# A change to a kernel

A Trainium2 kernel in Tile for eight cores. Each change is traced through the code before it is run; then its result is given, and at the end why.

## The inputs

From the reference program:

~~~python
D_MODEL = 2048
BATCH = 1
SEQ = 256
DEPTH = 1
HEAD_DIM = 128
A_HEADS = 8
DIL_PATTERNS = ((128, 1), (512, 4), (2048, 16))
B_Q_HEADS = 8
B_KV_HEADS = 2
GRID_W = 64
ROPE_THETA = 10000.0
Q_BLOCK = 128
NORM_EPS = 1e-6
PEER_HEADS = 8
PEER_N_KEYS = 128
PEER_N_EXPERTS = PEER_N_KEYS * PEER_N_KEYS
PEER_QUERY_DIM = 256
PEER_TOPK = 16
TOKEN_BLOCK = 128
A_WIDTH = A_HEADS * HEAD_DIM
B_Q_WIDTH = B_Q_HEADS * HEAD_DIM
B_KV_WIDTH = B_KV_HEADS * HEAD_DIM
MIX_WIDTH = A_WIDTH + B_Q_WIDTH
IN_COLS = 3 * A_WIDTH + B_Q_WIDTH + 2 * B_KV_WIDTH
kernel_name = "hybrid_dilated_gqa_peer_encoder"
_drawn_inputs = setup_float32
def setup_float32(seed: int = 0) -> dict:
    key = jax.random.key(0)
    ks = jax.random.split(key, 12)
    f32 = jnp.float32
    x = jax.random.normal(ks[0], (BATCH, SEQ, D_MODEL), f32)
    norm1_g = 1.0 + 0.02 * jax.random.normal(ks[1], (DEPTH, D_MODEL), f32)
    w_in = jax.random.normal(ks[2], (DEPTH, D_MODEL, IN_COLS), f32) * D_MODEL ** -0.5
    q_norm_g = 1.0 + 0.02 * jax.random.normal(ks[3], (DEPTH, HEAD_DIM), f32)
    k_norm_g = 1.0 + 0.02 * jax.random.normal(ks[4], (DEPTH, HEAD_DIM), f32)
    w_out = jax.random.normal(ks[5], (DEPTH, MIX_WIDTH, D_MODEL), f32) * MIX_WIDTH ** -0.5
    norm2_g = 1.0 + 0.02 * jax.random.normal(ks[6], (DEPTH, D_MODEL), f32)
    peer_w_query = jax.random.normal(ks[7], (DEPTH, D_MODEL, PEER_HEADS * PEER_QUERY_DIM), f32) * D_MODEL ** -0.5
    peer_sub_keys = jax.random.normal(ks[8], (DEPTH, PEER_HEADS, 2, PEER_N_KEYS, PEER_QUERY_DIM // 2), f32) * (PEER_QUERY_DIM // 2) ** -0.5
    peer_u = jax.random.normal(ks[9], (DEPTH, PEER_N_EXPERTS, D_MODEL), f32) * D_MODEL ** -0.5
    peer_v = jax.random.normal(ks[10], (DEPTH, PEER_N_EXPERTS, D_MODEL), f32) * PEER_HEADS ** -0.5
    final_norm_g = 1.0 + 0.02 * jax.random.normal(ks[11], (D_MODEL,), f32)
    return {"x": x, "norm1_g": norm1_g, "w_in": w_in, "q_norm_g": q_norm_g,
            "k_norm_g": k_norm_g, "w_out": w_out, "norm2_g": norm2_g,
            "peer_w_query": peer_w_query, "peer_sub_keys": peer_sub_keys,
            "peer_u": peer_u, "peer_v": peer_v, "final_norm_g": final_norm_g}
def setup_float32(seed=0):
    import zlib
    import numpy as np
    out = dict(_drawn_inputs(seed))
    spreads = {}
    factors = {'norm1_g': 3.409,
     'q_norm_g': 7.441,
     'k_norm_g': 8.0,
     'final_norm_g': 8.462,
     'norm2_g': 7.006}
    for name, (base, spread) in spreads.items():
        noise = np.random.default_rng([zlib.crc32(name.encode()), seed]).standard_normal(out[name].shape)
        drawn = base * np.exp(spread * noise) if base else spread * noise
        out[name] = __import__('jax').numpy.asarray(drawn.astype(out[name].dtype))
    for name, factor in factors.items():
        out[name] = (out[name] * factor).astype(out[name].dtype)
    return out
def setup_inputs():
    return {k: jnp.asarray(v).astype(jnp.bfloat16) for k, v in setup_float32(0).items()}
~~~

## The kernel

This version passes the check below. Parts that the changes do not touch are left out, as marked.

~~~python
import math
import ml_dtypes
import numpy as np
import concourse.bass as bass
from concourse import mybir
BF = mybir.dt.bfloat16
F32 = mybir.dt.float32
I32 = mybir.dt.int32
U32 = mybir.dt.uint32
FR = mybir.dt.float32r
A = mybir.AluOpType
AF = mybir.ActivationFunctionType
AX = mybir.AxisListType
G = [list(range(8))]
KB = 1024
EPS = 1e-6
SC = 128 ** -0.5
def input_shard_spec():
    return {
        "peer_u": (None, ("core_a", "core_b", "hbm"), None),
        "peer_v": (None, ("core_a", "core_b", "hbm"), None),
    }
def _consts():
    i = np.arange(128)
    ident = np.eye(128)
    iota = np.tile(i[None, :], (128, 1))
# ... lines 27 to 47 left out
    codes = np.tile(np.array(codes, dtype=np.int32)[None, :], (128, 1))
    return cb, rope, np.ascontiguousarray(bias), np.ascontiguousarray(codes)
SEG = ((0, 1, 16), (1, 2, 8), (2, 4, 5), (4, 8, 3), (8, 16, 1))
MAN = {mybir.EngineType.PE, mybir.EngineType.DVE, mybir.EngineType.Activation}
NC = sum((b - a) * n for a, b, n in SEG)
def exchange(tc, out, in_, stream=None, **kw):
    with tc.collective(replica_groups=G, shared_outs=[out], sems=1, stream=stream) as cc:
        (r,) = cc.sems
        n = cc.remote_dma_broadcast_einops(out, in_, remote_sem=r, **kw)
        cc.wait_inc(r, n, acquire=[out])
def kernel(tc, ins, outs):
# ... lines 59 to 66 left out
    with tc.sbuf_pool(name="big", bufs=1) as big, tc.sbuf_pool(name="sm", bufs=1) as sm, tc.psum_pool(name="ps", bufs=8) as pp:
        def ps(shape=(128, 512), dt=F32):
            return pp.tile(list(shape), dt, name="ps", tag="ps")
        def at(kb, shape, dt, name):
            return big.tile(list(shape), dt, name=name, offset=int(kb * KB))
        def st(shape, dt, name):
            return sm.tile(list(shape), dt, name=name)
        UT = [at(4 * i, [128, 8, 128, 2], BF, f"ut{i}") for i in range(16)]
        xt = [at(128 + 4 * t, [128, 2048], BF, f"x{t}") for t in range(2)]
        xhi = at(136, [128, 16, 256], BF, "xhi")
        xf = at(112, [128, 16, 256], FR, "xf")
        wkq = at(100, [128, 16, 192], FR, "wkq")
        wkf = at(92, [128, 16, 128], FR, "wkf")
        wqf = at(84, [128, 16, 128], FR, "wqf")
        wkv = at(62, [128, 16, 64], BF, "wkv")
        wqb = at(58, [128, 16, 128], BF, "wqb")
        wka = at(54, [128, 16, 128], BF, "wka")
        wqa = at(50, [128, 16, 128], BF, "wqa")
        wva = at(46, [128, 16, 128], BF, "wva")
        rope = at(44, [128, 2, 2, 128], F32, "rope")
        gq = at(37, [128, 128], BF, "gq")
        gk = at(37.25, [128, 128], BF, "gk")
        tq = at(40, [128, 2, 2, 128], F32, "tq")
        tk = at(38, [128, 2, 2, 128], F32, "tk")
        kvs = at(37.5, [128, 2, 64], F32, "kvs")
        kvr = at(33, [128, 8, 2, 64], F32, "kvr")
# ... lines 93 to 100 left out
        g1n = st([16, 128], BF, "g1n")
        g2c = st([128, 2], BF, "g2c")
        codes = st([128, NC], I32, "codes")
        def dep(x, y, sync=True):
            c = mybir.DependencyClass.Sync if sync else mybir.DependencyClass.NoSync
            tc.add_manual_dep(x.ins, y.ins.name, mybir.DependencyInfo(c, mybir.DependencyReason.DATA), reason="order")
        cbv = cb_d[:].rearrange("p (a b) -> p a b", a=7)
        nc.scalar.dma_start(out=cb[:, 0:1], in_=cbv[:, 0:1])
        nc.scalar.dma_start(out=g1n[:], in_=ins["norm1_g"][0].rearrange("(k p) -> k p", p=128))
        wi = ins["w_in"][0].rearrange("(k p) c -> p k c", p=128)
        kvc = 4096 + (pid // 4) * 128 + ((pid % 4) // 2) * 256 + (pid % 2) * 64
        for h in range(2):
            for t in range(2):
                nc.sync.dma_start(out=xt[t][:, 1024 * h:1024 * h + 1024], in_=ins["x"][0, 128 * t:128 * t + 128, 1024 * h:1024 * h + 1024])
            for k in range(2 * h, 2 * h + 2):
                nc.sync.dma_start(out=wkv[:, 4 * k:4 * k + 4], in_=wi[:, 4 * k:4 * k + 4, bass.ds(kvc, 64)])
        def load_w(w, c0):
            for h in range(4):
                nc.sync.dma_start(out=w[:, 4 * h:4 * h + 4], in_=wi[:, 4 * h:4 * h + 4, bass.ds(pid * 128 + c0, 128)])
        load_w(wqb, 3072)
        load_w(wka, 1024)
        nc.sync.dma_start(out=rope[:], in_=rope_d[:].rearrange("p (a b c) -> p a b c", a=2, b=2))
        nc.sync.dma_start(out=gq[:], in_=ins["q_norm_g"][0].partition_broadcast(128))
        nc.sync.dma_start(out=gk[:], in_=ins["k_norm_g"][0].partition_broadcast(128))
        nc.sync.dma_start(out=g2c[:], in_=ins["norm2_g"][0, bass.ds(pid * 256, 256)].rearrange("(m j) -> m j", j=2))
        load_w(wqa, 0)
        def load_late(g1_, g2_):
            def go(d, g):
                dep(d, g)
            go(nc.sync.dma_start(out=bias[:], in_=bias_d[bass.ds(pid, 1)].rearrange("a p (h c) -> (a p) h c", h=2)), g1_)
            for h in range(4):
                go(nc.sync.dma_start(out=wva[:, 4 * h:4 * h + 4], in_=wi[:, 4 * h:4 * h + 4, bass.ds(pid * 128 + 2048, 128)]), g1_)
            wov = ins["w_out"][0].rearrange("(a R p) c -> p a R c", a=2, R=8)
            for a in (0, 1):
                for h in range(2):
                    go(nc.sync.dma_start(out=wo[:, a, 4 * h:4 * h + 4], in_=wov[:, a, 4 * h:4 * h + 4, bass.ds(pid * 256, 256)]), g1_)
        def load_wq(qs, g):
            wqv = ins["peer_w_query"][0].rearrange("(R q i j) c -> R q i j c", R=8, q=8, i=16)
            for q in qs:
                d = nc.sync.dma_start(out=wq[:, q], in_=wqv[:, q, :, :, bass.ds(pid * 256, 256)])
                if g is not None:
                    dep(d, g)
        def load_skn(g):
            dep(nc.sync.dma_start(out=skn[:], in_=ins["peer_sub_keys"][0, bass.ds(pid, 1)].rearrange("a c n d -> n (a c) d")), g)
        def load_cb(g):
            dep(nc.sync.dma_start(out=cb[:, 1:7], in_=cbv[:, 1:7]), g)
            dep(nc.sync.dma_start(out=codes[:], in_=codes_d[:]), g)
        def load_u(i, gate=None):
            u = at(64 + 4 * i, [128, 4, 512], BF, f"u{i}")
            ul = ins["peer_u"][0, 128 * i:128 * i + 128].rearrange("(c el) (a f) -> el a c f", el=32, a=4)
            for a in range(4):
                d = nc.sync.dma_start(out=u[32 * a:32 * a + 32], in_=ul[:, a])
                if gate is not None:
                    dep(d, gate)
            return u
        def trans_u(i, u):
            uu = u[:].rearrange("p c f -> p (c f)").bitcast(U32).rearrange("p (c b q i) -> p q c b i", c=4, b=2, q=8)
            nc.vector.transpose(out=UT[i][:].rearrange("p q e j -> p (q e j)").bitcast(U32).rearrange("p (q c e) -> p q c e", q=8, c=4), in_=uu)
        us = []
        idb = cb[:, 0]
        idf = st([128, 128], F32, "idf")
        ones = st([128, 128], F32, "ones")
        onb = st([128, 1], BF, "onb")
        nhalf = st([128, 4], F32, "nhalf")
        wz = at(16, [128, 512], BF, "wz")
        with tc.manual_schedule(engines=MAN):
            nc.vector.memset(nhalf[:], -0.5)
            nc.vector.memset(wz[:], 0.0)
            nc.vector.memset(ones[:], 1.0)
            nc.vector.memset(onb[:], 1.0)
            nc.vector.tensor_copy(out=idf[:], in_=idb)
        wzs = st([128, 128], BF, "wzs")
        nc.gpsimd.memset(wzs[:], 0.0)
        def warm(n, src=None):
            p = ps()
            for _ in range(n):
                if src is None:
                    nc.tensor.matmul(p[:], lhsT=wz[:, 0:128], rhs=wz[:], start=True, stop=True)
                else:
                    nc.tensor.matmul(p[:, 0:256], lhsT=wzs[:], rhs=src, start=True, stop=True)
        def rstd_of(ms, name, w=2, eps=True):
            if eps:
                m = st([ms.shape[0], w], F32, name + "m")
                nc.gpsimd.tensor_scalar(out=m[:], in0=ms, scalar1=EPS, scalar2=None, op0=A.add)
                ms = m[:]
            r = st([ms.shape[0], w], F32, name)
            nc.gpsimd.tensor_tensor(out=r[:], in0=ms, in1=nhalf[0:ms.shape[0], 0:w], op=A.pow)
            return r
        def diag(col, name):
            dg = at(24, [128, 2, 128], F32, name + "d") if name == "r1b" else st([128, 2, 128], F32, name + "d")
            for t in range(2):
                nc.vector.tensor_scalar(out=dg[:, t], in0=idf[:], scalar1=col[:, t:t + 1], scalar2=None, op0=A.mult)
            return dg
        def rowcast(col, name, dg):
            p = ps()
            nc.tensor.matmul(p[:, 0:256], lhsT=ones[:], rhs=dg[:].rearrange("p t n -> p (t n)"), start=True, stop=True)
            r = at(42, [128, 256], F32, name) if name == "r1b" else st([128, 256], F32, name)
            nc.scalar.copy(out=r[:], in_=p[:, 0:256])
            return r
        ss1 = st([128, 2], F32, "ss1")
# ... lines 201 to 204 left out
        pkq = [ps(), ps()]
        def conv(dst, src, h):
            nc.vector.tensor_copy(out=dst[:, 4 * h:4 * h + 4], in_=src[:, 4 * h:4 * h + 4])
        with tc.manual_schedule(engines=MAN):
            nc.scalar.activation(out=dm[:], in_=nhalf[:], func=AF.Exp)
            warm(7)
            g1p = ps((128, 16), BF)
            nc.tensor.transpose(g1p[:], g1n[:], idb[0:16, 0:16])
            nc.vector.tensor_copy(out=g1[:], in_=g1p[:])
            for kk in range(8):
                p = [ps((128, 2, 128), BF), ps((128, 2, 128), BF)]
                for k in range(2):
                    for t in range(2):
                        c = (2 * kk + k) * 128
                        nc.tensor.transpose(p[k][:, t], xt[t][:, c:c + 128], idb)
                for k in range(2):
                    kc = 2 * kk + k
                    src = p[k][:].rearrange("p t n -> p (t n)")
                    if k and kk not in (2, 5):
                        nc.vector.tensor_scalar(out=xf[:, kc], in0=src, scalar1=g1[:, kc:kc + 1], scalar2=None, op0=A.mult)
                    else:
                        nc.scalar.activation(out=xf[:, kc], in_=src, func=AF.Copy, scale=g1[:, kc:kc + 1])
                if kk == 3:
                    warm(2)
            for h in range(4):
                nc.gpsimd.tensor_copy(out=wkq[:, 4 * h:4 * h + 4, 0:64], in_=wkv[:, 4 * h:4 * h + 4])
            warm(6)
            for h in range(4):
                conv(wkq[:, :, 64:192], wqb, h)
                for k in range(4 * h, 4 * h + 4):
                    for t in range(2):
                        nc.tensor.matmul(pkq[t][:, 0:192], lhsT=xf[:, k, 128 * t:128 * t + 128], rhs=wkq[:, k], start=k == 0, stop=k == 15)
            for t in range(2):
                nc.scalar.activation(out=(sqj if t else sqk)[:], in_=xt[t][:], func=AF.Square, scale=2048 ** -0.5, accum_out=ss1[:, t:t + 1])
            for t in range(2):
                gkv = nc.scalar.copy(out=kvs[:, t], in_=pkq[t][:, 0:64])
            r1 = rstd_of(ss1[:], "r1")
        for t in range(2):
            nc.gpsimd.tensor_copy(out=xs[:, t], in_=xt[t][:, bass.ds(pid * 256, 256)])
        load_late(gkv, None)
        load_wq(range(4), None)
        exchange(tc, kvr[:], kvs[:], stream="kv", repeat="R p a f -> S p R a f")
        for tab, g in ((tq, gq), (tk, gk)):
            nc.gpsimd.tensor_tensor(out=tab[:, 0], in0=rope[:, 0], in1=g[:].unsqueeze(1).to_broadcast([128, 2, 128]), op=A.mult)
            for e in range(2):
                nc.gpsimd.tensor_tensor(out=tab[:, 1, :, e::2], in0=rope[:, 1, :, e::2], in1=g[:, 1 - e::2].unsqueeze(1).to_broadcast([128, 2, 64]), op=A.mult)
        g2f = st([128, 2], F32, "g2f")
        nc.gpsimd.tensor_copy(out=g2f[:], in_=g2c[:])
        def hd_pass(p, w, k0=0, k1=16):
            for k in range(k0, k1):
                nc.tensor.matmul(p[:, 0:256], lhsT=w[:, k], rhs=xf[:, k], start=k == 0, stop=k == 15)
        sqs = st([128, 128], BF, "sqs")
        qkT = [None, None]
        def rope_norm(i, tab):
            ropd = at(18 + i, [128, 2, 128], F32, f"ropd{i}")
            rop2 = at(16 + i, [128, 2, 128], F32, f"rop2{i}")
            ssq = st([128, 2], F32, f"ssq{i}")
            for t in range(2):
                nc.scalar.activation(out=sqs[:], in_=qkB[:, i, t], func=AF.Square, scale=128 ** -0.5, accum_out=ssq[:, t:t + 1])
            for e in range(2):
                nc.vector.tensor_tensor(out=rop2[:, :, e::2], in0=qkB[:, i, :, 1 - e::2], in1=tab[:, 1, :, e::2], op=A.mult)
            nc.vector.tensor_tensor(out=ropd[:], in0=qkB[:, i], in1=tab[:, 0], op=A.mult)
            nc.vector.tensor_tensor(out=ropd[:], in0=ropd[:], in1=rop2[:], op=A.add)
            rn = rstd_of(ssq[:], f"rn{i}")
            return ropd, rn
        def rope_fin(i, ropd, rn):
            for t in range(2):
                nc.vector.tensor_scalar(out=ropd[:, t], in0=ropd[:, t], scalar1=rn[:, t:t + 1], scalar2=SC if i == 0 else None, op0=A.mult, **({"op1": A.mult} if i == 0 else {}))
        def rope_tr(i, ropd, p=None):
            p = p or ps()
            for t in range(2):
                nc.tensor.transpose(p[:, 128 * t:128 * t + 128], ropd[:, t], idf[:])
            qt = at(22 + i, [128, 256], FR, f"bT{i}")
            nc.scalar.copy(out=qt[:], in_=p[:, 0:256])
            qkT[i] = qt
        mixr = []
        mo_src = []
        b4 = (pid // 4) * 4
        vb = st([128, 2, 128], BF, "vb")
        kaT = at(28, [128, 256], FR, "kaT")
        qaT = at(32, [128, 256], FR, "qaT")
        va = st([128, 2, 128], BF, "va")
        with tc.manual_schedule(engines=MAN):
            pka = ps()
            for h in range(4):
                conv(wkf, wka, h)
                hd_pass(pka, wkf, 4 * h, 4 * h + 4)
            for t in range(2):
                nc.vector.tensor_scalar(out=qkB[:, 0, t], in0=pkq[t][:, 64:192], scalar1=r1[:, t:t + 1], scalar2=None, op0=A.mult)
            dg1 = diag(r1, "r1b")
            pqa = ps()
            conv(wqf, wqa, 0)
            rdq = rope_norm(0, tq)
            r1b = rowcast(r1, "r1b", dg1)
            hd_pass(pqa, wqf, 0, 4)
            conv(wqf, wqa, 1)
            hd_pass(pqa, wqf, 4, 8)
            rope_fin(0, *rdq)
            nc.scalar.copy(out=xhi[:, 0:4], in_=xf[:, 0:4])
            nc.scalar.copy(out=xhi[:, 4:8], in_=xf[:, 4:8])
            nc.vector.scalar_tensor_tensor(out=kaT[:], in0=pka[:, 0:256], scalar=SC, in1=r1b[:], op0=A.mult, op1=A.mult)
            rope_tr(0, rdq[0])
            for h in range(2, 4):
                conv(wqf, wqa, h)
                hd_pass(pqa, wqf, 4 * h, 4 * h + 4)
            for t in range(2):
                nc.vector.tensor_scalar(out=qkB[:, 1, t].rearrange("p (s f) -> p s f", s=2), in0=kvr[:, bass.ds(b4, 2), t], scalar1=r1[:, t:t + 1], scalar2=None, op0=A.mult)
            rdk = rope_norm(1, tk)
            nc.scalar.copy(out=xhi[:, 8:12], in_=xf[:, 8:12])
            for t in range(2):
                nc.scalar.activation(out=vb[:, t].rearrange("p (s f) -> p s f", s=2), in_=kvr[:, bass.ds(b4 + 2, 2), t], func=AF.Copy, scale=r1[:, t:t + 1])
            sA = [ps(), ps()]
            sB = [ps(), ps()]
            pk1 = ps()
            pva = [ps(), ps()]
            def va_pass(h):
                for t in range(2):
                    for k in range(4 * h, 4 * h + 4):
                        nc.tensor.matmul(pva[t][:, 0:128], lhsT=xhi[:, k, 128 * t:128 * t + 128], rhs=wva[:, k], start=k == 0, stop=k == 15)
            for t in range(2):
                for h in range(2):
                    nc.tensor.matmul(sA[t][:, 0:256], lhsT=idb, rhs=bias[:, h, 128 - 128 * t:384 - 128 * t], start=h == 0, stop=False)
            mx = st([128, 2, 2], F32, "mx")
            smx = st([128, 2, 2], F32, "smx")
            rc = st([128, 2, 2], F32, "rc")
            pe = [[at(58 + a + 0.5 * t, [128, 256], BF, f"pe{a}{t}") for t in range(2)] for a in range(2)]
            def smax(a, sc_):
                for t in range(2):
                    nc.vector.tensor_reduce(out=mx[:, a, t:t + 1], in_=sc_[t][:, 0:256], axis=AX.X, op=A.max, negate=True)
            def sexp(a, sc_):
                for t in range(2):
                    nc.scalar.activation(out=pe[a][t][:], in_=sc_[t][:, 0:256], func=AF.Exp, bias=mx[:, a, t:t + 1], scale=1.0, accum_out=smx[:, a, t:t + 1])
            def soft2(a, ts=(0, 1)):
                for t in ts:
                    nc.vector.reciprocal(out=rc[:, a, t:t + 1], in_=smx[:, a, t:t + 1])
                    nc.vector.tensor_scalar(out=pe[a][t][:], in0=pe[a][t][:], scalar1=rc[:, a, t:t + 1], scalar2=None, op0=A.mult)
            def ptr(a, t):
                p = ps((128, 2, 128), BF)
                for kt in range(2):
                    nc.tensor.transpose(p[:, kt], pe[a][t][:, 128 * kt:128 * kt + 128], idb)
                pT = at(60 + a + 0.5 * t, [128, 2, 128], BF, f"pT{a}{t}")
                (nc.scalar.copy if a else nc.vector.tensor_copy)(out=pT[:], in_=p[:])
                return pT
            mr = [[None, None], [None, None]]
            def pv(a, t, pT, v):
                o = ps()
                for kt in range(2):
                    nc.tensor.matmul(o[:, 0:128], lhsT=v[:, kt], rhs=pT[:, kt], start=kt == 0, stop=kt == 1)
                mo = st([128, 128], BF, f"mo{a}{t}")
                g = (nc.vector.tensor_copy if t or a else nc.scalar.copy)(out=mo[:], in_=o[:, 0:128])
                mr[a][t] = at(128 + 4 * a + 2 * t, [128, 8, 128], BF, f"mr{a}{t}")
                exchange(tc, mr[a][t][:], mo[:], stream=f"m{a}{t}", repeat="R p t -> S p R t")
                return g
            nc.vector.tensor_tensor(out=qaT[:], in0=pqa[:, 0:256], in1=r1b[:], op=A.mult)
            for t in range(2):
                nc.tensor.matmul(sA[t][:, 0:256], lhsT=qaT[:, 128 * t:128 * t + 128], rhs=kaT[:], start=False, stop=True)
            smax(0, sA)
            sexp(0, sA)
            nc.scalar.copy(out=xhi[:, 12:16], in_=xf[:, 12:16])
            rope_fin(1, *rdk)
            va_pass(0)
            rope_tr(1, rdk[0], pk1)
            va_pass(1)
            for t in range(2):
                nc.tensor.matmul(sB[t][:, 0:256], lhsT=qkT[0][:, 128 * t:128 * t + 128], rhs=qkT[1][:], start=True, stop=True)
            soft2(0)
            smax(1, sB)
            sexp(1, sB)
            pTA = [ptr(0, 0), ptr(0, 1)]
            va_pass(2)
            soft2(1)
            pT10 = ptr(1, 0)
            pT11 = ptr(1, 1)
            pv(1, 0, pT10, vb)
            gate0 = pv(1, 1, pT11, vb)
            va_pass(3)
            nc.scalar.activation(out=va[:, 0], in_=pva[0][:, 0:128], func=AF.Copy, scale=r1[:, 0:1])
            nc.vector.tensor_scalar(out=va[:, 1], in0=pva[1][:, 0:128], scalar1=r1[:, 1:2], scalar2=None, op0=A.mult)
            pv(0, 0, pTA[0], va)
            gate1 = pv(0, 1, pTA[1], va)
        load_wq(range(4, 8), gate0)
        load_skn(gate0)
        us += [load_u(0, gate1)]
        iotai = st([128, 128], I32, "iotai")
        nc.gpsimd.iota(iotai[:], pattern=[[1, 128]], base=0, channel_multiplier=0)
        msk = st([128, 3], I32, "msk")
        for c, v in enumerate((-128, -256, 127)):
            nc.gpsimd.iota(msk[:, c:c + 1], pattern=[[0, 1]], base=v, channel_multiplier=0)
        m15 = st([128, 2], I32, "m15")
        for c, v in enumerate((240, 15)):
            nc.gpsimd.iota(m15[:, c:c + 1], pattern=[[0, 1]], base=v, channel_multiplier=0)
        iok = st([128, 2, 16, 16], BF, "iok")
        for c, v in enumerate((16, 1)):
            nc.gpsimd.iota(iok[:, c], pattern=[[v, 16], [0, 16]], base=0, channel_multiplier=0, allow_small_or_imprecise_dtypes=True)
        fgb = at(176, [128, 256], BF, "fgb")
        x1b = st([128, 2, 256], BF, "x1b")
        x1q = at(60, [128, 2, 256], BF, "x1q")
        hT = at(144, [128, 16, 256], BF, "hT")
        ohA = at(128, [128, 4, 128, 8], BF, "ohA")
        ohB = at(152, [128, 4, 128, 8], BF, "ohB")
        io8 = at(52, [128, 128, 8], BF, "io8")
        dep(nc.gpsimd.iota(io8[:], pattern=[[1, 128], [0, 8]], base=0, channel_multiplier=0, allow_small_or_imprecise_dtypes=True), gate1)
        gr_ = [at(136 + 4 * h, [128, 8, 16, 16], BF, f"grr{h}") for h in range(2)]
        gsth = [at(160 + 4 * h, [128, 8, 16, 16], BF, f"gst{h}") for h in range(2)]
        hh = [at(28 + 4 * h, [128, 16, 128], BF, f"hh{h}") for h in range(2)]
        V = [None] * 16
        def trans(i):
            trans_u(i, us[i])
        x1s = at(177, [128, 8, 2, 256], BF, "x1s")
        NRAW = 4
        def mm(i, p, q0, q1):
            for q in range(q0, q1):
                for j in range(2):
                    if i >= NRAW:
                        nc.tensor.matmul(p[:, 0:256], lhsT=UT[i][:, q, :, j], rhs=x1s[:, q, j], start=(q == 0 and j == 0), stop=(q == 7 and j == 1))
                        continue
                    for t in range(2):
                        nc.tensor.matmul(p[:, 128 * t:128 * t + 128], lhsT=UT[i][:, q, :, j], rhs=x1t[t][j][:, q], start=(q == 0 and j == 0 and t == 0), stop=(q == 7 and j == 1), skip_group_check=True)
        def evac(i, p, r2b):
            if i < NRAW:
                nc.scalar.activation(out=hT[:, i], in_=act[:, i], func=AF.Gelu_apprx_tanh)
            else:
                nc.scalar.activation(out=hT[:, i], in_=p[:, 0:256], func=AF.Gelu_apprx_tanh)
        def chunk(i, r2b):
            p = ps()
            mm(i, p, 0, 8)
            evac(i, p, r2b)
        with tc.manual_schedule(engines=MAN):
            px = [[ps(), ps()], [ps(), ps()]]
            wos = wo[:].rearrange("p a R (m j) -> p a R j m", j=2)
            xsv = xs[:].rearrange("p t (m j) -> p t j m", j=2)
            for t in range(2):
                for j in range(2):
                    nc.tensor.matmul(px[t][j][:, 0:128], lhsT=xsv[:, t, j], rhs=idb, start=True, stop=False)
                    for R in range(8):
                        nc.tensor.matmul(px[t][j][:, 0:128], lhsT=wos[:, 1, R, j], rhs=mr[1][t][:, R], start=False, stop=False)
            x1gs = [st([128, 2, 128], BF, f"x1g{t}") for t in range(2)]
            for t in range(2):
                for j in range(2):
                    for R in range(8):
                        nc.tensor.matmul(px[t][j][:, 0:128], lhsT=wos[:, 0, R, j], rhs=mr[0][t][:, R], start=False, stop=R == 7)
                    if j == 0:
                        nc.vector.tensor_scalar(out=x1gs[t][:, 0], in0=px[t][0][:, 0:128], scalar1=g2f[:, 0:1], scalar2=None, op0=A.mult)
                    else:
                        gate = nc.scalar.activation(out=x1gs[t][:, 1], in_=px[t][1][:, 0:128], func=AF.Copy, scale=g2f[:, 1:2])
                    exchange(tc, x1t[t][j][:], x1gs[t][:, j], stream=f"x1{t}{j}", repeat="R (x i) t -> S (R i) x t", sizes=dict(i=16))
                for j in range(2):
                    nc.scalar.activation(out=x1q[:, j, 128 * t:128 * t + 128], in_=px[t][j][:, 0:128], func=AF.Square, scale=2048 ** -0.5)
            us += [load_u(1, gate), load_u(2, gate)]
            p = ps()
            for t in range(2):
                for j in range(2):
                    nc.tensor.matmul(p[:, t:t + 1], lhsT=x1q[:, j, 128 * t:128 * t + 128], rhs=onb[:], start=j == 0, stop=j == 1)
            ss2p = st([128, 2], F32, "ss2p")
            gate = nc.vector.tensor_scalar(out=ss2p[:], in0=p[:, 0:2], scalar1=EPS / 8, scalar2=None, op0=A.add)
            ss2r = st([128, 8, 2], F32, "ss2r")
            exchange(tc, ss2r[:], ss2p[:], stream="ss", repeat="R p t -> S p R t")
            trans(0)
            for t in range(2):
                for j in range(2):
                    nc.scalar.copy(out=x1b[:, j, 128 * t:128 * t + 128], in_=px[t][j][:, 0:128])
            x1r = st([128, 8, 2, 32], BF, "x1r")
            exchange(tc, x1r[:], x1b[:], stream="xr", rearrange="R m j (S t) -> S m R j t")
# ... lines 468 to 471 left out
            nc.vector.tensor_reduce(out=ss2[:], in_=ss2r[:].rearrange("p R t -> p t R"), axis=AX.X, op=A.add)
            r2 = rstd_of(ss2[:], "r2", 2, False)
            qTb = at(132, [128, 2, 256], BF, "qTb")
            pq = [ps(), ps()]
            def query(t, j):
                sl = slice(128 * t, 128 * t + 128)
                for c in range(2):
                    for q in range(8):
                        nc.tensor.matmul(pq[c][:, sl], lhsT=wq[:, q, j, 128 * c:128 * c + 128], rhs=x1t[t][j][:, q], start=(q == 0 and j == 0), stop=(q == 7 and j == 1))
                    if t == 1 and j == 1:
                        nc.scalar.copy(out=qTb[:, c], in_=pq[c][:, 0:256])
            query(0, 0)
            query(0, 1)
# ... lines 485 to 487 left out
            for c in range(2):
                nc.tensor.transpose(skp[:, c], skn[:, c], idb)
            nc.scalar.copy(out=skT[:], in_=skp[:])
            query(1, 1)
            dg2 = diag(r2, "r2b")
            trans(1)
            r2b = rowcast(r2, "r2b", dg2)
            pc = [ps() for _ in range(4)]
            mm(0, pc[0], 0, 2)
            p = ps()
            for t in range(2):
                for c in range(2):
                    nc.tensor.matmul(p[:, 256 * t + 128 * c:256 * t + 128 * c + 128], lhsT=qTb[:, c, 128 * t:128 * t + 128], rhs=skT[:, c], start=True, stop=True)
            sci = at(128, [128, 4, 128], I32, "sc")
            sc = sci[:].bitcast(F32)
            nc.vector.scalar_tensor_tensor(out=sci[:], in0=p[:].bitcast(I32).rearrange("p (a n) -> p a n", a=4), scalar=msk[:, 0:1], in1=iotai[:].unsqueeze(1).to_broadcast([128, 4, 128]), op0=A.bitwise_and, op1=A.bitwise_or)
            mm(0, pc[0], 2, 8)
            for q in range(0, 8, 4):
                for j in range(2):
                    for t in range(2):
                        nc.gpsimd.tensor_tensor(out=x1s[:, q:q + 4, j, 128 * t:128 * t + 128], in0=x1t[t][j][:, q:q + 4], in1=r2b[:, 128 * t:128 * t + 128].unsqueeze(1).to_broadcast([128, 4, 128]), op=A.mult)
            mm(1, pc[1], 0, 8)
            top = st([128, 2, 2, 16], F32, "top")
# ... lines 511 to 521 left out
            for i in range(4):
                nc.scalar.copy(out=act[:, i], in_=pc[i][:, 0:256])
                nc.gpsimd.tensor_tensor(out=act[:, i], in0=act[:, i], in1=r2b[:], op=A.mult)
            x1c = st([128, 2, 32, 8], BF, "x1c")
            for j in range(2):
                nc.gpsimd.tensor_copy(out=x1c[:, j], in_=x1r[:, :, j].rearrange("p c t -> p t c"))
            for t, c in tc4:
                nc.vector.max(out=top[:, t, c, 8:16], in_=scr[:, 2 * t + c])
# ... lines 530 to 533 left out
            for c in range(2):
                nc.scalar.copy(out=idr[:, c], in_=idxi[:, :, c].unsqueeze(3).to_broadcast([128, 2, 16, 16]))
            cand = st([128, 2, NC], F32, "cand")
            o = 0
# ... lines 538 to 549 left out
            nbm = st([128, 2], F32, "nbm")
            nc.vector.scalar_tensor_tensor(out=nbm[:], in0=best[:, :, 0], scalar=-1.0, in1=r2[:], op0=A.mult, op1=A.mult)
            for t in range(2):
                nc.vector.match_replace(out=scr[:, t, 0:NC], in_to_replace=best[:, t, 0:8], in_values=cand[:, t], imm_value=-3e38)
# ... lines 554 to 556 left out
            ge = st([128, 2, 16], F32, "ge")
            nc.scalar.activation(out=gz[:, 0:1], in_=nhalf[:, 0:1], func=AF.Exp)
            for t in range(2):
                nc.scalar.activation(out=ge[:, t], in_=best[:, t], func=AF.Exp, bias=nbm[:, t:t + 1], scale=r2[:, t:t + 1], accum_out=gz[:, t:t + 1])
            trans(5)
            pqi = st([128, 2, 2, 16], I32, "pqi")
# ... lines 563 to 566 left out
            L = st([128, 2, 48], F32, "L")
# ... lines 568 to 571 left out
            eqf = eq[:].rearrange("p c t a k -> p (c t a k)")
            nc.vector.tensor_tensor(out=eqf, in0=eqf, in1=idr[:].rearrange("p c t a k -> p (c t a k)"), op=A.mult)
            trans(7)
            eq4 = eq[:].rearrange("p c t a k -> p (c t) (a k)")
# ... lines 576 to 580 left out
            for t in range(2):
                nc.vector.tensor_scalar(out=L[:, t, 32:48], in0=ge[:, t], scalar1=gr[:, t:t + 1], scalar2=None, op0=A.mult)
            chunk(4, r2b)
            for i in range(4):
# ... lines 585 to 590 left out
            for t in range(2):
                nc.tensor.transpose(p[0:48, 128 * t:128 * t + 128], L[:, t], idf[:])
            LT = at(134, [48, 256], F32, "LT")
            gate2 = nc.scalar.copy(out=LT[:], in_=p[0:48, 0:256])
            mm(7, p7, 4, 8)
            evac(7, p7, r2b)
# ... lines 597 to 602 left out
            def load_v(i, h, g):
                d = nc.sync.dma_start(out=V[i][:, 1024 * h:1024 * h + 1024], in_=ins["peer_v"][0, 128 * i:128 * i + 128, 1024 * h:1024 * h + 1024])
                if g is not None:
                    dep(d, g)
            nLr = st([128, 2, 32], F32, "nLr")
            nc.gpsimd.tensor_scalar(out=nLr[:], in0=Lr[:, 1:3], scalar1=-1.0, scalar2=None, op0=A.mult)
            Lb = st([128, 3, 32], BF, "Lb")
            nc.vector.tensor_copy(out=Lb[:], in_=Lr[:])
            def onehots(b):
                sl = slice(8 * b, 8 * b + 8)
                nc.vector.tensor_tensor(out=ohA[:, b], in0=io8[:], in1=Lb[:, 0, sl].unsqueeze(1).to_broadcast([128, 128, 8]), op=A.is_equal)
                nc.vector.tensor_tensor(out=ohB[:, b, :, 4:8], in0=io8[:, :, 4:8], in1=Lb[:, 1, 8 * b + 4:8 * b + 8].unsqueeze(1).to_broadcast([128, 128, 4]), op=A.is_equal)
                nc.vector.tensor_tensor(out=ohB[:, b, :, 4:8], in0=ohB[:, b, :, 4:8], in1=Lb[:, 2, 8 * b + 4:8 * b + 8].unsqueeze(1).to_broadcast([128, 128, 4]), op=A.mult)
                for k in range(4):
                    t = 8 * b + k
                    if k < 2:
                        ab = sm.tile([128, 128], BF, name="ab", bufs=2)
                        nc.scalar.activation(out=ab[:], in_=cb[:, 1], func=AF.Abs, bias=nLr[:, 0, t:t + 1])
                        nc.scalar.activation(out=ohB[:, b, :, k], in_=ab[:], func=AF.Relu, bias=Lr[:, 2, t:t + 1], scale=nLr[:, 1, t:t + 1])
                    else:
                        nc.gpsimd.tensor_scalar(out=ohB[:, b, :, k], in0=cb[:, 1], scalar1=Lr[:, 1, t:t + 1], scalar2=Lr[:, 2, t:t + 1], op0=A.is_equal, op1=A.mult)
            def gmm(b):
                for u in range(2):
                    p = ps((128, 4, 128))
                    for t in range(4):
                        nc.tensor.matmul(p[:, t], lhsT=ohB[:, b, :, 4 * u + t], rhs=ohA[:, b, :, 4 * u + t], start=True, stop=True)
                    t0 = 8 * (b % 2) + 4 * u
                    gg = nc.scalar.copy(out=gsth[b // 2][:].rearrange("p s i t -> p t s i")[:, t0:t0 + 4], in_=p[:].rearrange("p t (s i) -> p t s i", s=8))
                if b % 2:
                    exchange(tc, gr_[b // 2][:], gsth[b // 2][:], stream=f"G{b // 2}", rearrange="R p S i t -> S p R i t")
                return gg
# ... lines 634 to 660 left out
            T = (16, 8, 8)
# ... lines 662 to 671 left out
            def hmul(h):
                for i in range(16):
                    o = hh[h][:, i]
                    o = o.rearrange("p (R t) -> p R t", R=8) if h == 0 else o.rearrange("p (a R t) -> p R a t", a=2, R=8)
                    a0, a1 = hT[:, i].rearrange("p (R t) -> p R t", R=8)[:, :, 16 * h:16 * h + 16], gr_[h][:, :, i]
                    if h:
                        a0, a1 = a0.rearrange("p R (a t) -> p R a t", a=2), a1.rearrange("p R (a t) -> p R a t", a=2)
                    nc.vector.tensor_tensor(out=o, in0=a0, in1=a1, op=A.mult)
            po0 = [part0[g][:].rearrange("p s t c -> p c (s t)") for g in range(2)]
            po3 = [part12[g][:].rearrange("p a s t c -> p c (a s t)") for g in range(2)]
            po = [po0, [p[:, :, 0:64] for p in po3], [p[:, :, 64:128] for p in po3], po3]
            def vmm(h, g, c0):
                n = 64 if h in (1, 2) else 128
                hx = hh[0] if h == 0 else hh[1]
                b0 = 64 if h == 2 else 0
                p = ps((128, 2, n))
                for c in range(2):
                    d0 = 256 * (c0 + c) + 128 * g
                    for i in range(16):
                        nc.tensor.matmul(p[:, c], lhsT=V[i][:, d0:d0 + 128], rhs=hx[:, i, b0:b0 + n], start=i == 0, stop=i == 15)
                e = nc.scalar.copy if (c0 // 2) % 2 else nc.vector.tensor_copy
                e(out=po[h][g][:, c0:c0 + 2], in_=p[:])
            def send(h, g):
                src = part0[g][:] if h == 0 else part[h][g]
                exchange(tc, pr[h][g][:], src, stream=f"p{g}", rearrange="R p S t c -> S p R t c")
            def ysum(h, g):
                yo = y[h][0:8 * T[h], 128 * g:128 * g + 128]
                for j in range(2):
                    nc.tensor.matmul(yo, lhsT=x1c[:, j, T0[h]:T0[h] + T[h]].rearrange("p t c -> p (t c)"), rhs=cb[:, 3 + 2 * g + j], start=j == 0, stop=False)
                for R in range(8):
                    nc.tensor.matmul(yo, lhsT=pr[h][g][:, R].rearrange("p t c -> p (t c)"), rhs=idb, start=False, stop=R == 7)
            def fin1(h):
                n = 8 * T[h]
                ysq = at(37 + h, [128, 256], F32, f"ysq{h}")
                nc.scalar.activation(out=ysq[0:n], in_=y[h][0:n, 0:256], func=AF.Square, scale=2048 ** -0.5, accum_out=yss[0:n, h:h + 1])
            def fin2(h):
                n = 8 * T[h]
                p = ps()
                nc.tensor.matmul(p[0:n, 0:1], lhsT=mkf[0:n, 0:n], rhs=yss[0:n, h:h + 1], start=True, stop=True)
                yt = st([n, 1], F32, f"yt{h}")
                nc.vector.tensor_scalar(out=yt[:], in0=p[0:n, 0:1], scalar1=EPS, scalar2=None, op0=A.add)
                r3 = rstd_of(yt[:], f"r3{h}", 1, False)
                yo = at(40 + 0.5 * h, [n, 256], BF, f"yo{h}")
                nc.vector.scalar_tensor_tensor(out=yo[:], in0=y[h][0:n, 0:256], scalar=r3[:, 0:1], in1=fgb[0:n], op0=A.mult, op1=A.mult)
                exchange(tc, yr[h][:], yo[:], stream="y", repeat="R p f -> S p R f")
# ... lines 717 to 756 left out
~~~

## The check

Each version is built for the chip and then run in the instruction-level simulator with its race detector on. The run must end, and the outputs must be finite and agree with the reference within bounds. A version can fail by a data race, a semaphore race, a deadlock, NaN or inf, wrong values, a read of memory that it has not written, or a refusal by the build. The simulator fills memory that was never written with NaN and refuses most reads of bytes that still belong to an earlier tile. Tile gives a tile its slot at its first write; tiles of one tag take their slots in the order in which the code first writes them, while other ready work may be reordered; a deadlock over slots is found when the kernel is built.

## Change 1, to the kernel above

~~~diff
--- before.py
+++ after.py
@@ -118,11 +118,11 @@
             for h in range(4):
                 nc.sync.dma_start(out=w[:, 4 * h:4 * h + 4], in_=wi[:, 4 * h:4 * h + 4, bass.ds(pid * 128 + c0, 128)])
         load_w(wqb, 3072)
-        load_w(wka, 1024)
         nc.sync.dma_start(out=rope[:], in_=rope_d[:].rearrange("p (a b c) -> p a b c", a=2, b=2))
         nc.sync.dma_start(out=gq[:], in_=ins["q_norm_g"][0].partition_broadcast(128))
         nc.sync.dma_start(out=gk[:], in_=ins["k_norm_g"][0].partition_broadcast(128))
         nc.sync.dma_start(out=g2c[:], in_=ins["norm2_g"][0, bass.ds(pid * 256, 256)].rearrange("(m j) -> m j", j=2))
+        load_w(wka, 1024)
         load_w(wqa, 0)
         def load_late(g1_, g2_):
             def go(d, g):
@@ -162,7 +162,7 @@
         ones = st([128, 128], F32, "ones")
         onb = st([128, 1], BF, "onb")
         nhalf = st([128, 4], F32, "nhalf")
-        wz = at(16, [128, 512], BF, "wz")
+        wz = at(12, [128, 512], BF, "wz")
         with tc.manual_schedule(engines=MAN):
             nc.vector.memset(nhalf[:], -0.5)
             nc.vector.memset(wz[:], 0.0)
@@ -242,14 +242,12 @@
         for t in range(2):
             nc.gpsimd.tensor_copy(out=xs[:, t], in_=xt[t][:, bass.ds(pid * 256, 256)])
         load_late(gkv, None)
-        load_wq(range(4), None)
         exchange(tc, kvr[:], kvs[:], stream="kv", repeat="R p a f -> S p R a f")
-        for tab, g in ((tq, gq), (tk, gk)):
+        def mktab(tab, g):
             nc.gpsimd.tensor_tensor(out=tab[:, 0], in0=rope[:, 0], in1=g[:].unsqueeze(1).to_broadcast([128, 2, 128]), op=A.mult)
             for e in range(2):
                 nc.gpsimd.tensor_tensor(out=tab[:, 1, :, e::2], in0=rope[:, 1, :, e::2], in1=g[:, 1 - e::2].unsqueeze(1).to_broadcast([128, 2, 64]), op=A.mult)
-        g2f = st([128, 2], F32, "g2f")
-        nc.gpsimd.tensor_copy(out=g2f[:], in_=g2c[:])
+        mktab(tq, gq)
         def hd_pass(p, w, k0=0, k1=16):
             for k in range(k0, k1):
                 nc.tensor.matmul(p[:, 0:256], lhsT=w[:, k], rhs=xf[:, k], start=k == 0, stop=k == 15)
@@ -286,31 +284,38 @@
         va = st([128, 2, 128], BF, "va")
         with tc.manual_schedule(engines=MAN):
             pka = ps()
-            for h in range(4):
+            for h in range(3):
                 conv(wkf, wka, h)
                 hd_pass(pka, wkf, 4 * h, 4 * h + 4)
             for t in range(2):
                 nc.vector.tensor_scalar(out=qkB[:, 0, t], in0=pkq[t][:, 64:192], scalar1=r1[:, t:t + 1], scalar2=None, op0=A.mult)
+            conv(wkf, wka, 3)
+            hd_pass(pka, wkf, 12, 16)
             dg1 = diag(r1, "r1b")
+            rdq = rope_norm(0, tq)
+            mktab(tk, gk)
+            g2f = st([128, 2], F32, "g2f")
+            nc.gpsimd.tensor_copy(out=g2f[:], in_=g2c[:])
+            r1b = rowcast(r1, "r1b", dg1)
             pqa = ps()
             conv(wqf, wqa, 0)
-            rdq = rope_norm(0, tq)
-            r1b = rowcast(r1, "r1b", dg1)
             hd_pass(pqa, wqf, 0, 4)
-            conv(wqf, wqa, 1)
-            hd_pass(pqa, wqf, 4, 8)
             rope_fin(0, *rdq)
             nc.scalar.copy(out=xhi[:, 0:4], in_=xf[:, 0:4])
+            nc.vector.scalar_tensor_tensor(out=kaT[:], in0=pka[:, 0:256], scalar=SC, in1=r1b[:], op0=A.mult, op1=A.mult)
+            conv(wqf, wqa, 1)
+            rope_tr(0, rdq[0])
+            hd_pass(pqa, wqf, 4, 8)
             nc.scalar.copy(out=xhi[:, 4:8], in_=xf[:, 4:8])
-            nc.vector.scalar_tensor_tensor(out=kaT[:], in0=pka[:, 0:256], scalar=SC, in1=r1b[:], op0=A.mult, op1=A.mult)
-            rope_tr(0, rdq[0])
             for h in range(2, 4):
                 conv(wqf, wqa, h)
                 hd_pass(pqa, wqf, 4 * h, 4 * h + 4)
+            nc.scalar.copy(out=xhi[:, 8:12], in_=xf[:, 8:12])
+            nc.vector.tensor_tensor(out=qaT[:], in0=pqa[:, 0:256], in1=r1b[:], op=A.mult)
             for t in range(2):
                 nc.vector.tensor_scalar(out=qkB[:, 1, t].rearrange("p (s f) -> p s f", s=2), in0=kvr[:, bass.ds(b4, 2), t], scalar1=r1[:, t:t + 1], scalar2=None, op0=A.mult)
             rdk = rope_norm(1, tk)
-            nc.scalar.copy(out=xhi[:, 8:12], in_=xf[:, 8:12])
+            nc.gpsimd.tensor_copy(out=xhi[:, 12:16], in_=xf[:, 12:16])
             for t in range(2):
                 nc.scalar.activation(out=vb[:, t].rearrange("p (s f) -> p s f", s=2), in_=kvr[:, bass.ds(b4 + 2, 2), t], func=AF.Copy, scale=r1[:, t:t + 1])
             sA = [ps(), ps()]
@@ -355,34 +360,34 @@
                 mr[a][t] = at(128 + 4 * a + 2 * t, [128, 8, 128], BF, f"mr{a}{t}")
                 exchange(tc, mr[a][t][:], mo[:], stream=f"m{a}{t}", repeat="R p t -> S p R t")
                 return g
-            nc.vector.tensor_tensor(out=qaT[:], in0=pqa[:, 0:256], in1=r1b[:], op=A.mult)
             for t in range(2):
                 nc.tensor.matmul(sA[t][:, 0:256], lhsT=qaT[:, 128 * t:128 * t + 128], rhs=kaT[:], start=False, stop=True)
             smax(0, sA)
             sexp(0, sA)
-            nc.scalar.copy(out=xhi[:, 12:16], in_=xf[:, 12:16])
+            warm(3)
+            va_pass(0)
+            va_pass(1)
             rope_fin(1, *rdk)
-            va_pass(0)
             rope_tr(1, rdk[0], pk1)
-            va_pass(1)
+            soft2(0)
+            va_pass(2)
             for t in range(2):
                 nc.tensor.matmul(sB[t][:, 0:256], lhsT=qkT[0][:, 128 * t:128 * t + 128], rhs=qkT[1][:], start=True, stop=True)
-            soft2(0)
             smax(1, sB)
             sexp(1, sB)
+            va_pass(3)
             pTA = [ptr(0, 0), ptr(0, 1)]
-            va_pass(2)
+            nc.scalar.activation(out=va[:, 0], in_=pva[0][:, 0:128], func=AF.Copy, scale=r1[:, 0:1])
+            nc.vector.tensor_scalar(out=va[:, 1], in0=pva[1][:, 0:128], scalar1=r1[:, 1:2], scalar2=None, op0=A.mult)
             soft2(1)
+            gate0 = pv(0, 0, pTA[0], va)
+            gate1 = pv(0, 1, pTA[1], va)
             pT10 = ptr(1, 0)
             pT11 = ptr(1, 1)
             pv(1, 0, pT10, vb)
-            gate0 = pv(1, 1, pT11, vb)
-            va_pass(3)
-            nc.scalar.activation(out=va[:, 0], in_=pva[0][:, 0:128], func=AF.Copy, scale=r1[:, 0:1])
-            nc.vector.tensor_scalar(out=va[:, 1], in0=pva[1][:, 0:128], scalar1=r1[:, 1:2], scalar2=None, op0=A.mult)
-            pv(0, 0, pTA[0], va)
-            gate1 = pv(0, 1, pTA[1], va)
-        load_wq(range(4, 8), gate0)
+            gate1 = pv(1, 1, pT11, vb)
+        load_wq(range(4), gate0)
+        load_wq(range(4, 8), gate1)
         load_skn(gate0)
         us += [load_u(0, gate1)]
         iotai = st([128, 128], I32, "iotai")
@@ -437,12 +442,12 @@
                 for j in range(2):
                     nc.tensor.matmul(px[t][j][:, 0:128], lhsT=xsv[:, t, j], rhs=idb, start=True, stop=False)
                     for R in range(8):
-                        nc.tensor.matmul(px[t][j][:, 0:128], lhsT=wos[:, 1, R, j], rhs=mr[1][t][:, R], start=False, stop=False)
+                        nc.tensor.matmul(px[t][j][:, 0:128], lhsT=wos[:, 0, R, j], rhs=mr[0][t][:, R], start=False, stop=False)
             x1gs = [st([128, 2, 128], BF, f"x1g{t}") for t in range(2)]
             for t in range(2):
                 for j in range(2):
                     for R in range(8):
-                        nc.tensor.matmul(px[t][j][:, 0:128], lhsT=wos[:, 0, R, j], rhs=mr[0][t][:, R], start=False, stop=R == 7)
+                        nc.tensor.matmul(px[t][j][:, 0:128], lhsT=wos[:, 1, R, j], rhs=mr[1][t][:, R], start=False, stop=R == 7)
                     if j == 0:
                         nc.vector.tensor_scalar(out=x1gs[t][:, 0], in0=px[t][0][:, 0:128], scalar1=g2f[:, 0:1], scalar2=None, op0=A.mult)
                     else:
~~~

### Trace

1. Hunks in order.
 - `load_w(wka, 1024)` moves behind the rope, gq, gk and g2c loads on the SP queue.
 - `wz` moves from KB 16 to KB 12 (128 x 512 bf16, 1 KiB per partition).
 - The early `load_wq(range(4), None)` goes. The table loop becomes `mktab`: tq is made at once, tk and `g2f` later.
 - The k/q projection section is reordered. The `xhi[:, 12:16]` copy goes to GpSimd, and `qaT` is formed earlier.
 - The attention section gains `warm(3)`. The va passes, softmax and pv calls change order, and gate0 and gate1 name other instructions.
 - `px` accumulates index a=0 first, then a=1.

2. Does moving the `wka` load leave a reader without data? `conv(wkf, wka, h)` is traced by Tile against the DMA write of slices 4h to 4h+4, so it waits on its completion. The region KB 54 to 58 is the same. Only arrival time changes.

3. Why `wz` had to move: `rop2` sits at `at(16 + i, ...)`, 2*128*4 = 1024 bytes, so rop20 takes KB 16 to 17. It is first written in `rope_norm(0, tq)`, before the new `warm(3)`, which reads `wz[:, 0:128]` and `wz[:]`. At KB 16 that read would meet another tile's bytes. At KB 12 to 13, the printed neighbours are UT[3] (KB 12 to 16), first written by trans(3), and rop20 from KB 16. No printed `trans` call stands before `warm(3)`; trans(0) comes in the later block. The memset of `wz` precedes every `warm`.

4. Could another tile lie at KB 12? Among the tiles declared in lines 93 to 100 and 201 to 204, wo, wq, qkB, bias and the sq buffers have offsets that are left out. Nothing printed puts one there, so this remains unsettled, not a finding.

5. `mktab(tk, gk)` now sits in the manual block. GpSimd is not in `MAN`, so it is scheduled by dependencies. Its inputs rope (KB 44 to 46) and gk (37.25 to 37.5) are printed with no overlapping writer before this point. The output tk (KB 38 to 40) is first read by `rope_norm(1, tk)`, which stands later. `g2f` is written from `g2c` before its first reader in the px block, under the same Python name in the function. That closes both moved producers.

6. Does the k projection still accumulate properly? Passes h=0, 1, 2 cover k=0..11, then `hd_pass(pka, wkf, 12, 16)` covers 12..15, with start only at k=0 and stop at 15. The qkB evacuations in between read pkq, whose groups stopped earlier. For pqa the trips are 0..4, 4..8, then 8..12 and 12..16. `rope_tr(0)` between the first two writes its own ps tile, hence another bank, so its start does not clear pqa's bits (the Trainium skill, PSUM page: the zero region is one bank by the quadrants written).

7. Is there a cycle among the manual queues around r1b? VectorE: diag, rope_norm(0) products, conv 0, rope_fin(0), kaT. ScalarE: two squares, r1b copy, xhi 0:4, bT0 copy. TensorE: k passes, rowcast, pqa pass 0, transposes, pqa pass 1. The rowcast needs dg1, which VectorE writes earlier. rope_fin needs rn0 from GpSimd, which needs the two squares, ahead on ScalarE. kaT needs r1b, whose copy needs only the rowcast. Every edge points backward in program order.

8. `qaT` moved up: it follows pass 3 of pqa and r1b, and TensorE reads it at the second sA matmul. sA opens with the two bias matmuls (start at h=0, stop=False) and ends with qaT by kaT, stop=True. The order is kept.

9. The GpSimd copy `xhi[:, 12:16]` reads SBUF float32r and writes SBUF bf16, with no PSUM operand, so it is legal for that engine. Its reader is `va_pass(3)` (k=12..15), later in the code. Slices 0:4, 4:8 and 8:12 are written by ScalarE before passes 0, 1 and 2. All sixteen k slices are covered.

10. PSUM slots with bufs=8. After pka and pqa have been consumed by kaT and qaT, first writes run: sA0, sA1, warm, pva0, pva1, pk1, sB0, sB1. That is exactly eight even if nothing were released. The next, ptr(0,0) and ptr(0,1), can take the slots of sA, whose readers smax(0) and sexp(0) stand earlier, or that of warm, which has no reader. Then o00, o01, ptr10, ptr11, o10 and o11 follow, after the pk1, sB and pva readers. Does any release wait on a later instruction? pva is read by the two va writes before pv(0,0); sB by smax(1) and sexp(1), before ptr(0,0). So no slot cycle.

11. Attention order: rope_fin(1) precedes rope_tr(1), and bT1 is copied before sB. soft2(0) precedes ptr(0, t); soft2(1) precedes ptr(1, t). va[:, 0] and va[:, 1] are written after va_pass(3) and before pv(0, t). On VectorE the order is rope_fin(1), soft2(0), smax(1), pTA copies, va[:, 1], soft2(1), mo01. soft2(1) waits for sexp(1), which ScalarE reaches after the bT1 copy. No backward wait arises.

12. Exchanges: streams m00, m01, m10, m11 each keep their own mo, mr and semaphore, and all cores run the same order. mr lies at KB 128 to 136 over xt, whose printed readers (transposes, Square, the xs copy) stand earlier and are tracked.

13. Gates: gate0 is the mo00 copy; gate1 ends as the mo11 copy from `pv(1, 1, ...)`. The wq loads wait on gate0 and gate1, and their first reader `query(0, 0)` is later. Neither gate depends on wq, skn or u0, so the SP queue cannot close a cycle. io8 (KB 52 to 54) lies over wqa, whose last conv is well before gate1.

14. px: wos index and mr index both change together, 1 with 1 and 0 with 0. Start stays on the identity matmul, stop on the last R of the second half. The fp32 sum has the same terms in another order.

15. Weighing: no fault follows from the printed lines. The riskiest new access is `warm(3)` reading wz after rop20 exists; `wz = at(12, ...)` closes it against every printed tile, with unseen offsets as the residual doubt (a stale read or slot deadlock there). The forecast is that the version passes.

Verdict before the run: it passes the check (chance of passing: 85 in 100).

### Result

The version passed the check.

## Why change 1 passed

A near version deadlocked:

~~~text
concourse.bass_interp.DeadlockException: Deadlock detected!
Tile rop20_397 (needed by I-401, InstTensorTensor from kernel.py::263) is waiting for a slot of tag 'offset=16384 bytes=1024 bufs=1 align_bytes=32' of pool 'big' (bufs=1); all of that tag's slots are held by wz_189.
If the tiles on a line above must be live at the same time, raise bufs= for their tag or give some of them another tag.
If tiles on the same bytes must be live at the same time, give one of them other bytes, for example with offset= or a larger ring window.
Core 0, ins I-402, InstTensorTensor from kernel.py::263 deadlocked waiting for instruction I-401, InstTensorTensor from kernel.py::263 to start in instruction I-402
[cut]
~~~

From that version to this one:

~~~diff
--- before.py
+++ after.py
@@ -163,5 +163,5 @@
         onb = st([128, 1], BF, "onb")
         nhalf = st([128, 4], F32, "nhalf")
-        wz = at(16, [128, 512], BF, "wz")
+        wz = at(12, [128, 512], BF, "wz")
         with tc.manual_schedule(engines=MAN):
             nc.vector.memset(nhalf[:], -0.5)
~~~

The fragile place is the last use of `wz`. In the kernel before the change its printed readers were `warm(7)`, `warm(2)` and `warm(6)`, all ahead of `rope_norm(0, tq)`, so KB 16 was free when `rop20` was first written there. The change adds `warm(3)` after the sA matmuls, so `wz` stays live past that write.

`rop20` comes from `at(16 + i, [128, 2, 128], F32, ...)`: 1024 bytes, as large as `wz`. With `wz` also at KB 16, the near version has two tiles on one slot with bufs=1. Its message names both: `rop20_397` (needed by I-401) waits for the slot held by `wz_189`. The message does not name the access that keeps `wz`, but the code does: `warm(3)` is the only read of `wz` that the change adds, and the kernel before it passed with `wz` at KB 16. TensorE reaches it only after the matmul that reads `qaT`, which VectorE writes after I-401, so the wait closes a cycle.

`wz = at(12, ...)` breaks it: KB 12 to 13 is disjoint from KB 16 to 17, and `UT[3]`, which covers KB 12 to 16, is needed only after this block. The rule comes from the message, with the accesses from the code: a tile's bytes pass to the next tile at its first write only once every access of the earlier one is done. The deadlock was found while building, so nothing of it reached a chip. The pass is a simulator result; on a chip, not run.

The trace in hindsight. Step 3 decided it, by tying the `wz` move to `rop20` and the new `warm(3)`, but its failure mode is false. "At KB 16 that read would meet another tile's bytes": the read never happens, because `rop20`'s first write waits for `wz`'s slot and the build deadlocks.

Step 8 is false in "TensorE reads it at the second sA matmul": two bias matmuls come first, so `qaT` is read by the third into each `sA[t]`.

Step 4 rested on left-out lines; the pass settles that no hidden tile at KB 12 breaks this build. The same holds for step 15's residual doubt about a slot deadlock. The eight PSUM first writes of step 10 recount correctly.

To carry over. When a change adds a later use of a fixed-offset scratch tile, list every tile whose bytes overlap it and is first written before that use: in an ordered schedule the new use can hold the slot that an earlier instruction waits for.
